# Two-layer transformer encoder with memory attention, dense FFN and routed experts

A Trainium2 kernel in raw Bass, and a series of changes to it. Each change is traced through the code, then its result is given.

The kernel is hand-synchronised: SP streams weights from HBM in numbered loads, and semaphores carry every order between engines. Each load lands in one of six `raw` slots, or, for the first `EARLY` expert loads, in the `early` buffer. ScalarE rounds it into `w_hi` and VectorE writes the remainder into `w_lo`, both rings of three slots, and TensorE multiplies with three split products. `landed` or `early_in` tells ScalarE that data is there, `cut_hi` and `cut_lo` follow the two cuts, and `w_used` frees a ring slot. In the expert part each hidden chunk is turned by TensorE, split into `at_hi` and `at_lo` by ScalarE and VectorE, and read by `expert_down`; a second round runs when an expert has more than `CAP` tokens.

## The inputs

The reference program's inputs, by name, type and shape:

~~~text
x: float32 [1, 256, 1024]
mem: float32 [1, 256, 1024]
norm_g: float32 [2, 4, 1024]
mem_norm_g: float32 [1024]
w_mem_kv: float32 [1024, 512]
a_w_in: float32 [1, 1024, 1536]
a_sink: float32 [1, 12]
a_w_out: float32 [1, 1024, 1024]
b_w_in: float32 [1, 1024, 2560]
b_lambda: float32 [1, 4, 64]
b_subln_g: float32 [1, 128]
b_w_out: float32 [1, 1024, 1024]
ffn_w_gate: float32 [1, 1024, 3584]
ffn_w_up: float32 [1, 1024, 3584]
ffn_w_down: float32 [1, 3584, 1024]
moe_w_router: float32 [1, 1024, 8]
moe_w_gate: float32 [1, 8, 1024, 3584]
moe_w_up: float32 [1, 8, 1024, 3584]
moe_w_down: float32 [1, 8, 3584, 1024]
~~~

## The kernel

This version passes the check below. Parts that the changes do not touch are left out, as marked.

~~~python
import math
from contextlib import ExitStack
import concourse.bass as bass
from concourse import mybir
F32 = mybir.dt.float32
F32R = mybir.dt.float32r
I32 = mybir.dt.int32
ACT = mybir.ActivationFunctionType
ALU = mybir.AluOpType
AX = mybir.AxisListType.X
P = 128
D = 1024
T = 256
TT = T // P
KC = D // P
HEAD = 64
MIX = 768
MEMW = 256
A_HEADS, A_KV = 12, 4
B_HEADS = 6
M_HEADS = 4
WINDOW = 128
DFF = 3584
FCH = 512
NCH = DFF // FCH
FT = FCH // P
NE = 8
EPS = 1e-6
CAP = P
ROUNDS = T // CAP
LAMBDA_INIT = 0.8 - 0.6 * math.exp(-0.3)
FAR = 1e32
SCALE = HEAD ** -0.5
RAW_SLOTS = 6
EARLY = 5
CUT_SLOTS = 3
FFN_H = 14
B_SLAB = 7 + 3 * NCH
MOE_H = 2 * (B_SLAB + 7)
ROUND_H = 6 * NCH * NE
def slopes(n):
    return [2.0 ** (-8.0 * (i + 1) / n) for i in range(n)]
GROUPS = ([("A", h, 0) for h in range(A_HEADS)] + [("M", h, 0) for h in range(M_HEADS)]
          + [("B", h, c) for h in range(B_HEADS) for c in range(2)] + [("M", h, 0) for h in range(M_HEADS)])
PHASES = [(0, A_HEADS + M_HEADS), (A_HEADS + M_HEADS, len(GROUPS))]
ITEM_OF = {}
for _g, (_k, _h, _c) in enumerate(GROUPS):
    if _k != "B" or _c == 1:
        ITEM_OF[_g] = len(ITEM_OF)
GROUP_OF = {v: g for g, v in ITEM_OF.items()}
PR = 4
def combines(g):
    return GROUPS[g][0] == "B" and GROUPS[g][2] == 1
def scaled_upto(g):
    return sum(not combines(i) for i in range(g + 1))
def combined_upto(g):
    return sum(combines(i) for i in range(g + 1))
# ... lines 58 to 64 left out
def build_encoder(nc, x, mem, norm_g, mem_norm_g, w_mem_kv, a_w_in, a_sink, a_w_out, b_w_in, b_lambda,
                  b_subln_g, b_w_out, ffn_gate, ffn_up, ffn_down, router, moe_gate, moe_up, moe_down, out):
    ctx = ExitStack()
    with ctx:
        def sb(name, shape, dt=F32):
            return ctx.enter_context(nc.sbuf_tensor(name, shape, dt))
        def sem(name):
            return ctx.enter_context(nc.semaphore(name))
        raw = sb("raw", [P, RAW_SLOTS, 4, 512])
        w_hi = sb("w_hi", [P, CUT_SLOTS, 4, 512], F32R)
        w_lo = sb("w_lo", [P, CUT_SLOTS, 4, 512], F32R)
        x_sb = sb("x_sb", [P, TT, D])
        tok = sb("tok", [P, TT, D])
        act_hi = sb("act_hi", [P, KC, T], F32R)
        act_lo = sb("act_lo", [P, KC, T], F32R)
        at_hi = sb("at_hi", [P, FT, T], F32R)
        at_lo = sb("at_lo", [P, FT, T], F32R)
        g_row = sb("g_row", [P, 2, D])
        ident = sb("ident", [P, P])
        ones = sb("ones", [P, P])
        before = sb("before", [P, P])
        slot_no = sb("slot_no", [P, P])
        ARENA = 14336
        arena = sb("arena", [P, ARENA])
        g_rows = sb("g_rows", [40, P])
        g_col = sb("g_col", [P, 40])
        router_sb = sb("router_sb", [P, KC, NE])
        router2 = sb("router2", [P, KC, 2 * NE], F32R)
        cell = sb("cell", [P, 2])
        sink = sb("sink", [P, A_HEADS])
        sink8 = sb("sink8", [P, A_HEADS])
        sub_g = sb("sub_g", [P, 1])
        small = sb("small", [P, 48])
        per_group = sb("per_group", [P, 7, PR, TT])
        rt = sb("rt", [P, 16, TT * NE])
# ... lines 100 to 103 left out
            def __init__(self):
                self.at = 0
# ... lines 106 to 158 left out
        bank = [ctx.enter_context(nc.psum_tensor(f"bank{i}", [P, 512], F32)) for i in range(8)]
# ... lines 160 to 196 left out
        MEM_N, A_N, FFN_N, B_N, MOE_N = range(5)
        row_gains = [norm_g[0, 1], norm_g[0, 3], norm_g[1, 1], norm_g[1, 2], norm_g[1, 3]]
        def t_job(c0, dst):
            return ("T", c0, dst)
        def r_jobs(c0, w, dst):
            return [("R", c0, w, t, dst(t)) for t in range(TT)]
# ... lines 203 to 222 left out
        TURNS = {s: n for n, s in enumerate(sorted(slabs))}
        A_PROJ, A_OUT = [1, 2, 3, 4], [5, 6]
        def first_bank(s):
            return 4 * ((TURNS[s] + (s in A_OUT)) % 2)
        B_PROJ, B_OUT = list(range(B_SLAB, B_SLAB + 5)), [B_SLAB + 5, B_SLAB + 6]
        def raw_at(c, turns=0):
            if isinstance(turns, int) and MOE_H <= c + 6 * turns < MOE_H + EARLY:
                i = c + 6 * turns - MOE_H
                return early[:, i, :, :], early_in[i], 16
            if (c + 6 * turns if isinstance(turns, int) else c + 6) >= MOE_H + EARLY:
                c -= EARLY
            slot = c % RAW_SLOTS
            return raw[:, slot, :, :], landed[slot], 16 * (c // RAW_SLOTS + 1) + 16 * turns
        def spread_bank(i):
            return (bank[7], score_bank(len(GROUPS) - 3), score_bank(len(GROUPS) - 2))[i]
        LAST_BANKS = [(1, 3), (0, 2)]
        def turn_bank(k, c):
            return bank[(0 if k == B_N else 4) + c // 2]
        def score_bank(g):
            return bank[(2, 3, 6)[(g - PHASES[g >= PHASES[1][0]][0]) % 3]]
        block = ctx.enter_context(nc.Block())
        @block.sync
        def _(sp):
            def load(h, c, src, view=None, moe=False):
                if moe and isinstance(h, int) and h < MOE_H + EARLY:
                    i = h - MOE_H
                    sp.wait_ge(sub_lo, B_HEADS // 2)
                    dst, here = early[:, i, :, :], early_in[i]
                else:
                    slot = (c - (EARLY if moe else 0)) % RAW_SLOTS
                    if not isinstance(h, int) or h >= RAW_SLOTS:
                        first = moe and isinstance(h, int) and h < MOE_H + EARLY + RAW_SLOTS
                        sp.wait_ge(cut_lo, h - (RAW_SLOTS - 1) - (EARLY if first else 0))
                    dst, here = raw[:, slot, :, :], landed[slot]
                if view is None:
                    dst = dst.rearrange("p a n -> p (a n)").rearrange("p (q n) -> p q n", q=2)
                else:
                    dst = dst[:, :, 0:view]
                sp.dma_start(dst, src).then_inc(here, 16)
            def load_cols(h, c, w, c0, width):
                v = w.rearrange("(k p) f -> p k f", p=P)
                for i in range(2):
                    load(h + i, c + i, v[:, 4 * i:4 * i + 4, c0:c0 + width], width)
            def load_chunk(h, c, w, j, moe=False):
                v = w.rearrange("(k p) (j f) -> j p k f", p=P, f=FCH)[j]
                for i in range(2):
                    load(h + i, c + i, v[:, 4 * i:4 * i + 4, :], FCH, moe)
            def load_down(h, c, w, j, moe=False):
                v = w.rearrange("(j q p) n -> j p q n", q=FT, p=P)[j]
                for i in range(2):
                    load(h + i, c + i, v[:, 2 * i:2 * i + 2, :], None, moe)
            def load_slab(s):
                w, c0, width, _ = slabs[s]
                load_cols(2 * s, 2 * s, w, c0, width)
            sp.dma_start(g_rows[0:8, :], mem_norm_g.rearrange("(c p) -> c p", p=P)).then_inc(gains_in, 16)
            for i in range(2):
                sp.dma_start(g_rows[8 + 16 * i:24 + 16 * i, :],
                             norm_g[i, 0:4:2, :].rearrange("a (c p) -> a c p", p=P)).then_inc(gains_in, 16)
            sp.dma_start(mem_sb, mem[0].rearrange("(t p) d -> p t d", p=P)).then_inc(mem_in, 16)
            load_slab(0)
            sp.dma_start(x_sb[:, :, :], x[0].rearrange("(t p) d -> p t d", p=P)).then_inc(x_in, 16)
            for s in range(1, 7):
                load_slab(s)
            load_chunk(FFN_H, FFN_H, ffn_gate[0], 0)
            load_chunk(FFN_H + 2, FFN_H + 2, ffn_up[0], 0)
            with sp.Fori(1, NCH) as j:
                c = FFN_H - 2
                load_chunk(c + 6 * j, c, ffn_gate[0], j)
                load_chunk(c + 6 * j + 2, c + 2, ffn_up[0], j)
                load_down(c + 6 * j + 4, c + 4, ffn_down[0], j - 1)
            load_down(FFN_H + 40, FFN_H + 40, ffn_down[0], NCH - 1)
            for s in B_PROJ + B_OUT:
                load_slab(s)
            def load_experts(base):
                c = MOE_H + base
                load_chunk(c, c, moe_gate[0, 0], 0, True)
                load_chunk(c + 2, c + 2, moe_up[0, 0], 0, True)
                c -= 2
                def chunk(h, e, j, e_down, j_down):
                    load_chunk(h, c, moe_gate[0, e], j, True)
                    load_chunk(h + 2, c + 2, moe_up[0, e], j, True)
                    load_down(h + 4, c + 4, moe_down[0, e_down], j_down, True)
                for j in (1, 2):
                    chunk(c + 6 * j, 0, j, 0, j - 1)
                with sp.Fori(3, NCH) as j:
                    chunk(c + 6 * j, 0, j, 0, j - 1)
                with sp.Fori(1, NE) as e:
                    chunk(c + 42 * e, e, 0, e - 1, NCH - 1)
                    with sp.Fori(1, NCH) as j:
                        chunk(c + 42 * e + 6 * j, e, j, e, j - 1)
                load_down(c + ROUND_H, c + ROUND_H, moe_down[0, NE - 1], NCH - 1, True)
            load_experts(0)
            sp.wait_ge(routed, 1)
            over = sp.value_load(over_i[0:1, 0:1], min_val=0, max_val=T)
            with sp.If(over > CAP):
                load_experts(ROUND_H)
            for t in range(TT):
                sp.wait_ge(res_done, 7 + t)
                sp.dma_start(out[0, t * P:(t + 1) * P, :], x_sb[:, t, :]).then_inc(stored, 16)
            sp.wait_ge(stored, 16 * TT)
        @block.gpsimd
        def _(pool):
            pool.dma_start(lam_in[:, :, :], b_lambda[0].unsqueeze(0).broadcast_to([P, 4, HEAD])).then_inc(consts_in, 16)
            pool.dma_start(sink[:, :], a_sink.broadcast_to([P, A_HEADS])).then_inc(consts_in, 16)
            pool.dma_start(sub_g[:, :], b_subln_g.rearrange("a p -> p a")).then_inc(consts_in, 16)
            pool.dma_start(router_sb[:, :, :], router[0].rearrange("(k p) e -> p k e", p=P)).then_inc(consts_in, 16)
            nc.gpsimd.memset(ident[:, :], 0.0).then_inc(pool_step, 1)
            nc.gpsimd.memset(ones[:, :], 1.0).then_inc(pool_step, 1)
            nc.gpsimd.iota(slot_no[:, :], [[1, P]], base=0, channel_multiplier=0,
                           allow_small_or_imprecise_dtypes=True).then_inc(consts, 1)
            for t in range(TT):
                nc.gpsimd.iota(rev[:, t, :], [[-1, NE]], base=NE, channel_multiplier=0,
                               allow_small_or_imprecise_dtypes=True).then_inc(consts, 1)
            nc.gpsimd.iota(dist_w[:, :, :], [[P, TT], [-1, T]], base=0, channel_multiplier=1,
                           allow_small_or_imprecise_dtypes=True).then_inc(consts, 1)
            pool.wait_ge(pool_step, 2)
            nc.gpsimd.affine_select(out=ident[:, :], in_=ident[:, :], compare_op=ALU.not_equal, fill=1.0,
                                    base=0, pattern=[[-1, P]], channel_multiplier=1).then_inc(consts, 1)
            nc.gpsimd.affine_select(out=before[:, :], in_=ones[:, :], compare_op=ALU.is_gt, fill=0.0,
                                    base=0, pattern=[[1, P]], channel_multiplier=-1).then_inc(consts, 1)
            pool.wait_ge(evac_act, TURNS[1] + 1)
            pool.wait_ge(evac_dve, TURNS[1] + 1)
            for i in range(2):
                pool.dma_start(kT[HEAD * i:HEAD * i + HEAD, 2:4, :],
                               kT[HEAD * (1 - i):HEAD * (1 - i) + HEAD, 0:2, :]).then_inc(k_swapped, 16)
            def load_gain(r):
                if r >= 2:
                    pool.wait_ge(res_done, 2 * (r - 1))
                pool.dma_start(g_row[:, r % 2, :], row_gains[r].unsqueeze(0).broadcast_to([P, D])).then_inc(g_in[r % 2], 16)
            load_gain(0)
            load_gain(1)
            def scale_probs(g):
                b = g % PR
                pool.wait_ge(inverted, scaled_upto(g))
                nc.gpsimd.tensor_scalar(p_buf[:, b, 1, :], p_buf[:, b, 1, :], inv[:, b, 1:2],
                                        None, ALU.mult).then_inc(scaled1, 1)
            def attention(phase):
                for g in range(*PHASES[phase]):
                    if not combines(g):
                        scale_probs(g)
            attention(0)
            pool.wait_ge(blk_done, 8)
            nc.gpsimd.memset(y[:, :, :], 0.0).then_inc(y_added, 1)
            load_gain(2)
            load_gain(3)
            attention(1)
            load_gain(4)
            nc.gpsimd.memset(y[:, :, :], 0.0).then_inc(y_acc, 1)
            pool.wait_ge(g_in[1], 32)
            pool.wait_ge(normed, 5 * TT)
            pool.wait_ge(turned, 20)
            for t in range(TT):
                nc.gpsimd.tensor_tensor(tok[:, t, :], tok[:, t, :], g_row[:, 1, :], ALU.mult).then_inc(rows_done, 1)
        @block.scalar
        def _(act):
            def cut(h, width=512):
                src, here, n = raw_at(h)
                ring = h % CUT_SLOTS
                act.wait_ge(here, n)
                if h >= CUT_SLOTS:
                    act.wait_ge(w_used, h - (CUT_SLOTS - 1))
                nc.scalar.activation(w_hi[:, ring, :, 0:width], src[:, :, 0:width],
                                     ACT.Copy).then_inc(cut_hi, 1)
# ... lines 386 to 392 left out
            def load_table(func):
                nc.scalar.activation(cell[:, 1:2], cell[:, 0:1], func)
            def width_of(h):
                return slabs[h // 2][2] if h // 2 in slabs else 512
            def cut_next(s):
                for h in (2 * s + 2, 2 * s + 3):
                    cut(h, width_of(h))
# ... lines 400 to 407 left out
            roots = [0]
            def squares_of(src, t):
                nc.scalar.activation(junk[:, t, :], src[:, t, :], ACT.Square,
                                     accum_out=ss[:, t:t + 1]).then_inc(squares, 1)
            def root_of(t0, t1):
                roots[0] += 1
                act.wait_ge(mean_sq, roots[0])
                nc.scalar.activation(root[:, t0:t1], ms[:, t0:t1], ACT.Sqrt).then_inc(rooted, 1)
            def norm(src, tiles_done=None):
                for t in range(TT):
                    if tiles_done:
# ... lines 419 to 458 left out
            def finish_block(v):
# ... lines 460 to 464 left out
                if GROUPS[GROUP_OF[v]][0] == "B":
# ... lines 466 to 468 left out
                    nc.scalar.activation(o_raw[:, h, :], src, ACT.Copy)
                    nc.scalar.activation(sq[:, h % 2, :], src, ACT.Square).then_inc(blk_hi, 1)
                else:
                    nc.scalar.activation(act_hi[:, u % 8, :], src, ACT.Copy).then_inc(blk_hi, 1)
            def attention(phase):
                g0, g1 = PHASES[phase]
# ... lines 475 to 489 left out
            def sub_his(i):
                act.wait_ge(sub_y, i + 1)
                nc.scalar.activation(act_hi[:, 2 * i:2 * i + 2, :], o_raw[:, 2 * i:2 * i + 2, :], ACT.Copy,
                                     scale=sub_gs).then_inc(sub_hi, 1)
            def first_chunk(c, n, tiles):
                cut(c + 3)
                silu(n, tiles, c)
                cut(c + 4)
                cut(c + 5)
            def silu(n, tiles, h):
                act.wait_ge(w_used, h + 2)
                if not isinstance(n, int) or n >= 1:
                    act.wait_ge(hid_done, n)
                for t in range(tiles):
                    last = nc.scalar.activation(sil[:, t, :], bank[t][:, :], ACT.Silu)
                last.then_inc(silu_done, 1)
            def hidden_hi(n, tiles, place=0):
                act.wait_ge(hid_turned, n + 1)
                for t in range(tiles):
                    last = nc.scalar.activation(at_hi[:, :, (place + t) * P:(place + t + 1) * P],
                                                bank[6 + t][:, :].rearrange("p (f t) -> p f t", f=FT), ACT.Copy)
                last.then_inc(at_hi_done, 1)
            def chunk(c, turns, n, tiles, extra=None, last_cut=True):
                cut_at(c + 2, turns)
                cut_at(c + 3, turns)
                silu(n, tiles, c + 6 * turns)
                hidden_hi(n - 1, tiles)
                cut_at(c + 4, turns)
                cut_at(c + 5, turns)
                if extra:
                    extra()
                cut_at(c + 6, turns)
                if last_cut:
                    cut_at(c + 7, turns)
# ... lines 524 to 562 left out
            cut(FFN_H + 42)
            act.wait_ge(y_added, 4 * NCH - 1)
            squares_of(y, 0)
            cut(FFN_H + 43)
            root_of(0, 1)
            act.wait_ge(y_added, 4 * NCH + 1)
            squares_of(y, 1)
            root_of(1, 2)
# ... lines 571 to 602 left out
            def expert_out(h):
                act.wait_ge(w_used, h + 1)
                nc.scalar.activation(y_e[:, 0:512], bank[4][:, :], ACT.Copy).then_inc(ye_act, 1)
            def copy_pickT(q):
                act.wait_ge(pick_ps, q + 1)
                nc.scalar.activation(pickT[:, :, :].rearrange("p a b -> p (a b)"), bank[7][:, 0:T],
                                     ACT.Copy).then_inc(pick_T, 1)
            def experts(r):
                c = MOE_H + r * ROUND_H
                n0 = NCH + r * NCH * NE
                q0 = r * NE
                gathered_hi(q0)
                first_chunk(c, n0, 1)
                c -= 2
                def rest(e):
                    if not isinstance(e, int) or e >= 1:
                        copy_pickT(q0 + e - 1)
                    chunk(c + 6, 7 * e, n0 + 7 * e + 1, 1)
                    with act.Fori(2, NCH - 1) as j:
                        chunk(c, 7 * e + j, n0 + 7 * e + j, 1)
                    last = isinstance(e, int) and e == NE - 1
                    chunk(c + 36, 7 * e, n0 + 7 * e + 6, 1,
                          (lambda: copy_pickT(q0 + e)) if last else (lambda: gathered_hi(q0 + e + 1)),
                          last_cut=not last)
                rest(0)
                with act.Fori(1, NE - 1) as e:
                    chunk(c, 7 * e, n0 + 7 * e, 1)
                    expert_out(c + 42 * e + 5)
                    rest(e)
                chunk(c, 7 * (NE - 1), n0 + 7 * (NE - 1), 1)
                expert_out(c + 42 * (NE - 1) + 5)
                rest(NE - 1)
                hidden_hi(n0 + NE * NCH - 1, 1, 1)
                cut(c + ROUND_H + 1)
                expert_out(c + ROUND_H + 1)
            experts(0)
            act.wait_ge(routed, 1)
            over = act.value_load(over_i[0:1, 0:1], min_val=0, max_val=T)
            with act.If(over > CAP):
                for h in range(3):
                    cut(MOE_H + ROUND_H + h)
                experts(1)
            load_table(ACT.Sqrt)
            act.wait_ge(y_final, 1)
            norm(y)
        @block.vector
        def _(dve):
            steps = [0]
            squares_seen = [0]
            def chained(ins):
                steps[0] += 1
                ins.then_inc(dve_step, 1)
                dve.wait_ge(dve_step, steps[0])
            def cut(c, turns=0, width=512):
                ring = c % CUT_SLOTS
                dve.wait_ge(cut_hi, c + 1 + 6 * turns)
                nc.vector.tensor_tensor(w_lo[:, ring, :, 0:width], raw_at(c, turns)[0][:, :, 0:width],
                                        w_hi[:, ring, :, 0:width].bitcast(F32), ALU.subtract).then_inc(cut_lo, 1)
            def width_of(h):
                return slabs[h // 2][2] if h // 2 in slabs else 512
            def cut_next(s):
                for h in (2 * s + 2, 2 * s + 3):
                    cut(h, 0, width_of(h))
# ... lines 666 to 673 left out
            def mean_of(t0, t1):
                nc.vector.tensor_scalar(ms[:, t0:t1], ss[:, t0:t1], 1.0 / D, EPS,
                                        ALU.mult, ALU.add).then_inc(mean_sq, 1)
            def mean_of_squares(t):
                squares_seen[0] += 1
                dve.wait_ge(squares, squares_seen[0])
                mean_of(t, t + 1)
            def inverse_of(t0, t1):
                roots_seen[0] += 1
                dve.wait_ge(rooted, roots_seen[0])
                chained(nc.vector.reciprocal(rstd[:, t0:t1], root[:, t0:t1]))
            def norm_rows(src):
                for t in range(TT):
                    mean_of_squares(t)
# ... lines 688 to 708 left out
            def y_gains(r, t):
                dve.wait_ge(g_in[r % 2], 16 * (r // 2 + 1))
                chained(nc.vector.tensor_tensor(tok[:, t, :], y[:, t, :], g_row[:, r % 2, :], ALU.mult))
            def residual(t):
                nc.vector.scalar_tensor_tensor(out=x_sb[:, t, :], in0=tok[:, t, :], scalar=rstd[:, t:t + 1],
                                               in1=x_sb[:, t, :], op0=ALU.mult,
                                               op1=ALU.add).then_inc(res_done, 1)
# ... lines 716 to 771 left out
            def finish_block(v):
# ... lines 773 to 777 left out
                else:
                    dve.wait_ge(blk_hi, u + 1)
                    nc.vector.tensor_tensor(act_lo[:, u % 8, :], bank[4 + u % 2][:, 0:T],
                                            act_hi[:, u % 8, :].bitcast(F32), ALU.subtract).then_inc(blk_done, 1)
            def second_cut(s):
                cut(2 * s + 3, 0, width_of(2 * s + 3))
# ... lines 784 to 805 left out
            def sub_rows(i):
                dve.wait_ge(sub_spread, i + 1)
                nc.vector.tensor_tensor(o_raw[:, 2 * i:2 * i + 2, :], o_raw[:, 2 * i:2 * i + 2, :],
                                        spread_bank(i)[:, :].rearrange("p (h t) -> p h t", h=2),
                                        ALU.mult).then_inc(sub_y, 1)
            def sub_los(i):
                dve.wait_ge(sub_hi, i + 1)
                dve.wait_ge(sub_y, i + 1)
                nc.vector.scalar_tensor_tensor(out=act_lo[:, 2 * i:2 * i + 2, :], in0=o_raw[:, 2 * i:2 * i + 2, :],
                                               scalar=sub_gs, in1=act_hi[:, 2 * i:2 * i + 2, :].bitcast(F32),
                                               op0=ALU.mult, op1=ALU.subtract).then_inc(sub_lo, 1)
            def hidden(n, tiles, h):
                dve.wait_ge(silu_done, n + 1)
                dve.wait_ge(w_used, h + 4)
                for t in range(tiles):
                    last = nc.vector.tensor_tensor(hid[:, t, :], bank[2 + t][:, :], sil[:, t, :], ALU.mult)
                last.then_inc(hid_done, 1)
            def hidden_lo(n, tiles, place=0):
                dve.wait_ge(at_hi_done, n + 1)
                for t in range(tiles):
                    last = nc.vector.tensor_tensor(at_lo[:, :, (place + t) * P:(place + t + 1) * P],
                                                   bank[6 + t][:, :].rearrange("p (f t) -> p f t", f=FT),
                                                   at_hi[:, :, (place + t) * P:(place + t + 1) * P].bitcast(F32),
                                                   ALU.subtract)
                last.then_inc(at_done, 1)
            def add_down(m, h, tile_done=None):
                for i in range(4):
                    t, f = i // 2, i % 2
                    if i < 3:
                        dve.wait_ge(down_ps, 3 * m + i + 1)
                    else:
                        dve.wait_ge(w_used, h + 1)
                    dst = y[:, t, 512 * f:512 * f + 512]
                    dve.wait_ge(y_added, 4 * m + i + 1)
                    nc.vector.tensor_tensor(dst, bank[4 + f][:, :], dst, ALU.add).then_inc(y_added, 1)
                    if i == 1 and tile_done:
                        tile_done()
            def chunk(c, turns, n, tiles, after_turn=None, after_hidden=None, down=None, last_cut=True):
                cut(c + 2, turns)
                cut(c + 3, turns)
                hidden_lo(n - 1, tiles)
                if after_turn:
                    after_turn()
                cut(c + 4, turns)
                cut(c + 5, turns)
                hidden(n, tiles, c + 6 * turns)
                if after_hidden:
                    after_hidden()
                cut(c + 6, turns)
                if down is not None:
                    add_down(down, c + 5 + 6 * turns)
                if last_cut:
                    cut(c + 7, turns)
            def first_chunk(c, n, tiles):
                for i in range(3, 6):
                    cut(c + i)
                hidden(n, tiles, c)
# ... lines 863 to 881 left out
            nc.vector.tensor_tensor(router2[:, :, NE:2 * NE], router_sb[:, :, :],
                                    router2[:, :, 0:NE].bitcast(F32), ALU.subtract).then_inc(act_step, 1)
            dve.wait_ge(consts, 6)
            chained(nc.vector.scalar_tensor_tensor(out=dist[:, :, :], in0=dist_w[:, :, :], scalar=-1.0,
# ... lines 886 to 897 left out
            def last_projection(s, g0):
                cut(2 * s + 2, 0, width_of(2 * s + 2))
                max_of(g0)
                max_of(g0 + 1)
                evacuate(s)
# ... lines 903 to 916 left out
            cut(FFN_H + 42)
            add_down(NCH - 1, FFN_H + 41, lambda: (dve.wait_ge(y_added, 4 * NCH - 1), y_gains(1, 0)))
            dve.wait_ge(y_added, 4 * NCH + 1)
            add_y(1)
            norm_rows(x_sb)
# ... lines 922 to 942 left out
            def per_expert(v):
                return v.unsqueeze(2).broadcast_to([P, TT, NE])
# ... lines 945 to 949 left out
            chained(nc.vector.tensor_tensor(logit, logit_parts[:, 1], r_tmp, ALU.add))
            def top(src, best, eq, first, mask):
                chained(nc.vector.reduce_max(best, src, AX))
                chained(nc.vector.tensor_tensor(eq, src, per_expert(best), ALU.is_equal))
# ... lines 954 to 959 left out
            top(logit2, m2, eq2, r2, mask2)
            nc.vector.tensor_tensor(m_d, m2, m1, ALU.subtract).then_inc(gap, 1)
            nc.vector.tensor_tensor(chosen, mask1, mask2, ALU.add).then_inc(chosen_done, 1)
            dve.wait_ge(gap_exp, 1)
# ... lines 964 to 971 left out
            def pick_rows(dst, e, done):
                for t in range(TT):
                    col = NE * t
                    last = nc.vector.tensor_scalar(dst[:, t, :], slot_no[:, :],
                                                   rt[:, 9, :][:, bass.ds(e + col, 1)],
                                                   rt[:, 8, :][:, bass.ds(e + col, 1)], ALU.is_equal, ALU.mult)
                last.then_inc(done, 1)
            def gathered_lo(q):
                for i in range(2):
                    dve.wait_ge(xe_hi, 2 * q + i + 1)
                    nc.vector.tensor_tensor(act_lo[:, 4 * i:4 * i + 4, 0:P],
                                            bank[1 + 2 * i][:, :].rearrange("p (c t) -> p c t", c=4),
                                            act_hi[:, 4 * i:4 * i + 4, 0:P].bitcast(F32),
                                            ALU.subtract).then_inc(xe_done, 1)
            def expert_out(h):
                dve.wait_ge(w_used, h + 1)
                nc.vector.tensor_copy(y_e[:, 512:1024], bank[5][:, :]).then_inc(ye_dve, 1)
# ... lines 989 to 997 left out
            def experts(r):
                c = MOE_H + r * ROUND_H
                n0 = NCH + r * NCH * NE
                q0 = r * NE
                gathered_lo(q0)
                first_chunk(c, n0, 1)
                c -= 2
                def rest(e):
                    prev = not isinstance(e, int) or e >= 1
                    q = q0 + e - 1
                    chunk(c + 6, 7 * e, n0 + 7 * e + 1, 1,
                          (lambda: add_scattered(q, e - 1, 0)) if prev else None,
                          (lambda: add_scattered(q, e - 1, 1)) if prev else None)
                    with dve.Fori(2, NCH - 1) as j:
                        chunk(c, 7 * e + j, n0 + 7 * e + j, 1)
                    last = isinstance(e, int) and e == NE - 1
                    chunk(c + 36, 7 * e, n0 + 7 * e + 6, 1,
                          (lambda: pick_rows(pick2, e, picked2)) if last else (lambda: pick_rows(pick, e + 1, picked)),
                          None if last else (lambda: gathered_lo(q0 + e + 1)), last_cut=not last)
                rest(0)
                with dve.Fori(1, NE - 1) as e:
                    chunk(c, 7 * e, n0 + 7 * e, 1)
                    expert_out(c + 42 * e + 5)
                    pick_rows(pick2, e - 1, picked2)
                    rest(e)
                chunk(c, 7 * (NE - 1), n0 + 7 * (NE - 1), 1)
                expert_out(c + 42 * (NE - 1) + 5)
                pick_rows(pick2, NE - 2, picked2)
                rest(NE - 1)
                hidden_lo(n0 + NE * NCH - 1, 1, 1)
                cut(c + ROUND_H + 1)
                expert_out(c + ROUND_H + 1)
                for t in range(TT):
                    add_scattered(q0 + NE - 1, NE - 1, t, LAST_BANKS[t])
                dve.wait_ge(y_acc, 2 * NE * (r + 1) + 1)
            pick_rows(pick, 0, picked)
            dve.wait_ge(pos_ps, 2)
            chained(nc.vector.tensor_copy(counts, bank[5][:, 0:NE]))
            chained(nc.vector.reduce_max(over_f, counts, AX))
            nc.vector.tensor_copy(over_i[:, :], over_f).then_inc(routed, 1)
            dve.wait_ge(routed, 1)
            cut(MOE_H + 2)
            over = dve.value_load(over_i[0:1, 0:1], min_val=0, max_val=T)
            experts(0)
            with dve.If(over > CAP):
                nc.vector.tensor_scalar(pos, pos, -float(CAP), None, ALU.add).then_inc(moved, 1)
                dve.wait_ge(moved, 1)
# ... lines 1045 to 1052 left out
        def _(pe):
            def three(o, l_hi, l_lo, r_hi, r_lo, start, stop):
                nc.tensor.matmul(o, l_hi, r_hi, start=start, stop=False)
                nc.tensor.matmul(o, l_hi, r_lo, start=False, stop=False)
                return nc.tensor.matmul(o, l_lo, r_hi, start=False, stop=stop)
            def project(s, k_ready=None, between=None):
                n = TURNS[s]
                if n >= 2:
# ... lines 1061 to 1063 left out
                for i in range(2):
                    h = 2 * s + i
                    ring = h % CUT_SLOTS
                    if k_ready is not None:
                        pe.wait_ge(act_done, 4 * k_ready + 2 * i + 2)
                    pe.wait_ge(cut_lo, h + 1)
                    for b, job in enumerate(jobs):
                        for a in range(4):
# ... lines 1072 to 1166 left out
            def attention(phase):
# ... lines 1168 to 1185 left out
                values(ITEM_OF[g1 - 1])
            def gate_or_up(h, c, first_bank, tiles, k_ready=None, rows_of=None):
                for i in range(2):
                    ring = (c + i) % CUT_SLOTS
                    if k_ready is not None:
                        pe.wait_ge(act_done, 4 * k_ready + 2 * i + 2)
                    if rows_of is not None:
                        pe.wait_ge(xe_done, 2 * rows_of + i + 1)
                    pe.wait_ge(cut_lo, h + i + 1)
                    for t in range(tiles):
                        for a in range(4):
# ... lines 1197 to 1201 left out
                return last
            def turn_hidden(n, tiles):
                pe.wait_ge(hid_done, n + 1)
                for t in range(tiles):
# ... lines 1206 to 1209 left out
            def dense_down(h, c, n):
                pe.wait_ge(at_done, n + 1)
                pe.wait_ge(cut_lo, h + 2)
                for i in range(4):
                    t, f = i // 2, i % 2
                    pe.wait_ge(y_added, 4 * n + max(i, 1))
                    for a in range(FT):
                        ring = (c + a // 2) % CUT_SLOTS
                        col = (a % 2) * D + 512 * f
                        r_hi, r_lo = (m[:, ring, :, :].rearrange("p a n -> p (a n)")[:, col:col + 512]
                                      for m in (w_hi, w_lo))
                        last = three(bank[4 + f][:, :], at_hi[:, a, t * P:(t + 1) * P], at_lo[:, a, t * P:(t + 1) * P],
                                     r_hi, r_lo, a == 0, a == FT - 1)
                        if i == 3 and a % 2 == 1:
                            last.then_inc(w_used, 1)
                    if i < 3:
                        last.then_inc(down_ps, 1)
            def expert_down(h, c, n, first, last_chunk, between=None, place=0):
                pe.wait_ge(at_done, n + 1)
                for i in range(2):
                    ring = (c + i) % CUT_SLOTS
                    pe.wait_ge(cut_lo, h + i + 1)
                    for a in range(2):
                        for f in range(2):
                            col = a * D + 512 * f
                            r_hi, r_lo = (m[:, ring, :, :].rearrange("p a n -> p (a n)")[:, col:col + 512]
                                          for m in (w_hi, w_lo))
                            last = three(bank[4 + f][:, :], at_hi[:, 2 * i + a, place * P:(place + 1) * P],
                                         at_lo[:, 2 * i + a, place * P:(place + 1) * P],
                                         r_hi, r_lo, first and i == 0 and a == 0, last_chunk and i == 1 and a == 1)
                    last.then_inc(w_used, 1)
                    if between and i == 0:
                        between()
            pe.wait_ge(consts, 6)
            pe.wait_ge(gains_in, 16 * 3)
            nc.tensor.transpose(bank[0][:, 0:40], g_rows[:, :], ident[0:40, 0:40]).then_inc(g_turned, 1)
            pe.wait_ge(g_turned, 2)
            turn_rows(0)
            project(0, 0, lambda: (pe.wait_ge(act_done, 4), turn_rows(1)))
            pe.wait_ge(act_done, 8)
            for s in A_PROJ[:-1]:
# ... lines 1251 to 1297 left out
            nc.tensor.matmul(bank[1][:, NE:2 * NE], ones[:, :], ch[0], start=True, stop=False)
            nc.tensor.matmul(bank[1][:, NE:2 * NE], before[:, :], ch[1], start=False, stop=True).then_inc(pos_ps, 1)
            nc.tensor.matmul(bank[5][:, 0:NE], ones[:, :], ch[0], start=True, stop=False)
            nc.tensor.matmul(bank[5][:, 0:NE], ones[:, :], ch[1], start=False, stop=True).then_inc(pos_ps, 1)
            pe.wait_ge(rows_done, 2)
            def gather(q):
# ... lines 1304 to 1316 left out
            def scatter(q, t, banks=(1, 3)):
                if t == 0:
                    pe.wait_ge(pick_T, q + 1)
                    pe.wait_ge(ye_act, q + 1)
                    pe.wait_ge(ye_dve, q + 1)
                elif banks[0] == 1:
                    pe.wait_ge(y_acc, 2 * q + 2)
                for f in range(2):
                    last = nc.tensor.matmul(bank[banks[f]][:, :], pickT[:, t, :], y_e[:, 512 * f:512 * f + 512],
                                            start=True, stop=True)
                last.then_inc(scattered, 1)
            def experts(r):
                c = MOE_H + r * ROUND_H
                n0 = NCH + r * NCH * NE
                q0 = r * NE
                if r >= 1:
                    pe.wait_ge(y_acc, 2 * q0 + 1)
                gather(q0)
                pe.wait_ge(silu_done, n0)
                gate_or_up(c, c, 0, 1, rows_of=q0)
                gate_or_up(c + 2, c + 2, 2, 1)
                c -= 2
                def chunk(h, n, first=False, last=False, mid=None, late=None, rows_of=None, in_down=None):
                    pe.wait_ge(silu_done, n)
                    gate_or_up(h, c, 0, 1, rows_of=rows_of)
                    turn_hidden(n - 1, 1)
                    if mid:
                        mid()
                    gate_or_up(h + 2, c + 2, 2, 1)
                    if late:
                        late()
                    expert_down(h + 4, c + 4, n - 1, first, last, in_down)
                def rest(e):
                    prev = not isinstance(e, int) or e >= 1
                    q = q0 + e - 1
                    if prev:
                        turn_pick(q)
                    chunk(c + 42 * e + 6, n0 + 7 * e + 1, True, False,
                          (lambda: scatter(q, 0)) if prev else None,
                          (lambda: scatter(q, 1)) if prev else None)
                    with pe.Fori(2, NCH - 1) as j:
                        chunk(c + 42 * e + 6 * j, n0 + 7 * e + j)
                    last = isinstance(e, int) and e == NE - 1
                    def next_rows():
                        if prev:
                            pe.wait_ge(y_acc, 2 * q + 3)
                        gather(q0 + e + 1)
                    if last:
                        chunk(c + 42 * e + 36, n0 + 7 * e + 6, late=lambda: turn_pick(q0 + e),
                              in_down=lambda: turn_hidden(n0 + 7 * e + 6, 1))
                    else:
                        chunk(c + 42 * e + 36, n0 + 7 * e + 6, late=next_rows)
                rest(0)
                with pe.Fori(1, NE - 1) as e:
                    chunk(c + 42 * e, n0 + 7 * e, last=True, rows_of=q0 + e)
                    rest(e)
                e = NE - 1
                chunk(c + 42 * e, n0 + 7 * e, last=True, rows_of=q0 + e)
                rest(e)
                expert_down(c + ROUND_H, c + ROUND_H, n0 + NE * NCH - 1, False, True, place=1)
                for t in range(TT):
                    scatter(q0 + NE - 1, t, LAST_BANKS[t])
            experts(0)
            pe.wait_ge(routed, 1)
            over = pe.value_load(over_i[0:1, 0:1], min_val=0, max_val=T)
            with pe.If(over > CAP):
                experts(1)
_INS = ['x', 'mem', 'norm_g', 'mem_norm_g', 'w_mem_kv', 'a_w_in', 'a_sink', 'a_w_out', 'b_w_in', 'b_lambda',
        'b_subln_g', 'b_w_out', 'ffn_w_gate', 'ffn_w_up', 'ffn_w_down', 'moe_w_router', 'moe_w_gate', 'moe_w_up',
        'moe_w_down']
_OUTS = [((1, T, D), 'float32')]
def kernel(**inputs):
    import numpy as _np
    import concourse.bacc as _bacc
    from concourse import mybir as _mybir
    from concourse.bass_utils import run_bass_kernel_spmd as _run
    nc = _bacc.Bacc("TRN2", target_bir_lowering=False, num_devices=1)
    arrays, args = {}, []
    for name in _INS:
        a = _np.ascontiguousarray(inputs[name])
        arrays[f"in_{name}_dram"] = a
        args.append(nc.dram_tensor(f"in_{name}_dram", a.shape, _mybir.dt.from_np(a.dtype), kind="ExternalInput").ap())
    for i, (shape, dtype) in enumerate(_OUTS):
        dt = _mybir.dt.from_np(_np.dtype(dtype))
        args.append(nc.dram_tensor(f"out_{i}_dram", shape, dt, kind="ExternalOutput").ap())
# ... lines 1402 to 1405 left out
~~~

## The check

Each version is built for the chip and then run in the instruction-level simulator with its race detector on. The run must end, and the outputs must be finite and agree with the reference within bounds. A version can fail by a data race (a PSUM bank conflict among them), a semaphore race, a deadlock, NaN or inf, wrong values, a read of memory that it has not written, or a refusal by the build. The simulator fills memory that was never written with NaN and refuses most reads of bytes that still belong to an earlier tile.

## Change 1, to the kernel above

~~~diff
--- before.py
+++ after.py
@@ -251,8 +251,7 @@
                 else:
                     slot = (c - (EARLY if moe else 0)) % RAW_SLOTS
                     if not isinstance(h, int) or h >= RAW_SLOTS:
-                        first = moe and isinstance(h, int) and h < MOE_H + EARLY + RAW_SLOTS
-                        sp.wait_ge(cut_lo, h - (RAW_SLOTS - 1) - (EARLY if first else 0))
+                        sp.wait_ge(cut_lo, h - (RAW_SLOTS - 1) - (EARLY if moe == "first" else 0))
                     dst, here = raw[:, slot, :, :], landed[slot]
                 if view is None:
                     dst = dst.rearrange("p a n -> p (a n)").rearrange("p (q n) -> p q n", q=2)
@@ -263,11 +262,11 @@
                 v = w.rearrange("(k p) f -> p k f", p=P)
                 for i in range(2):
                     load(h + i, c + i, v[:, 4 * i:4 * i + 4, c0:c0 + width], width)
-            def load_chunk(h, c, w, j, moe=False):
+            def load_chunk(h, c, w, j, moe=None):
                 v = w.rearrange("(k p) (j f) -> j p k f", p=P, f=FCH)[j]
                 for i in range(2):
                     load(h + i, c + i, v[:, 4 * i:4 * i + 4, :], FCH, moe)
-            def load_down(h, c, w, j, moe=False):
+            def load_down(h, c, w, j, moe=None):
                 v = w.rearrange("(j q p) n -> j p q n", q=FT, p=P)[j]
                 for i in range(2):
                     load(h + i, c + i, v[:, 2 * i:2 * i + 2, :], None, moe)
~~~

The change makes `load` subtract `EARLY` from its `cut_lo` wait only when `moe == "first"`, and gives `load_chunk` and `load_down` the default `moe=None`. Two things are to be checked: whether every `cut_lo` count `load` waits for can be reached without the load it holds back, and whether each refill of a `raw` slot still follows the cuts that read its old contents.

`load_experts` still passes `True` as `moe`, which never equals `"first"`, so every wait of `load` on `cut_lo` is now for `h - 5`. `MOE_H` is 70 and loads 70 to 74 still go to `early`, so only loads 75 to 80 change: their counts rise from 65..70 to 70..75. VectorE's `cut` adds one per load, so 75 stands for cuts 0 to 74, whose data comes from loads 0 to 74, all issued by SP before load 75. Cut 74 also needs `w_used` at 72, which is weights 0 to 71, and `first_chunk` cuts 73 and 74 before 75. No count depends on a load that it holds back.

Loads 75 to 80 take slots 4, 5, 0, 1, 2, 3, last filled by loads 64 to 69. Those cuts bring `cut_lo` to 65..70, below the new waits of 70..75. From load 81 on, the slot's old content is load `h - 6`, whose cut makes the count `h - 5`. `cut` on VectorE waits for `cut_hi`, so `cut_lo` covers ScalarE's read too. For the other loads `None` is as false as `False`.

Verdict: it passes the check.

Result: the version passed the check.

## Change 2, to the kernel above

~~~diff
--- before.py
+++ after.py
@@ -295,22 +295,22 @@
                 load_slab(s)
             def load_experts(base):
                 c = MOE_H + base
-                load_chunk(c, c, moe_gate[0, 0], 0, True)
-                load_chunk(c + 2, c + 2, moe_up[0, 0], 0, True)
+                start = "later" if base else "early"
+                load_chunk(c, c, moe_gate[0, 0], 0, start)
+                load_chunk(c + 2, c + 2, moe_up[0, 0], 0, start)
                 c -= 2
-                def chunk(h, e, j, e_down, j_down):
-                    load_chunk(h, c, moe_gate[0, e], j, True)
-                    load_chunk(h + 2, c + 2, moe_up[0, e], j, True)
-                    load_down(h + 4, c + 4, moe_down[0, e_down], j_down, True)
-                for j in (1, 2):
-                    chunk(c + 6 * j, 0, j, 0, j - 1)
-                with sp.Fori(3, NCH) as j:
+                def chunk(h, e, j, e_down, j_down, moe="later"):
+                    load_chunk(h, c, moe_gate[0, e], j, moe)
+                    load_chunk(h + 2, c + 2, moe_up[0, e], j, moe)
+                    load_down(h + 4, c + 4, moe_down[0, e_down], j_down, moe)
+                chunk(c + 6, 0, 1, 0, 0, "later" if base else "first")
+                with sp.Fori(2, NCH) as j:
                     chunk(c + 6 * j, 0, j, 0, j - 1)
                 with sp.Fori(1, NE) as e:
                     chunk(c + 42 * e, e, 0, e - 1, NCH - 1)
                     with sp.Fori(1, NCH) as j:
                         chunk(c + 42 * e + 6 * j, e, j, e, j - 1)
-                load_down(c + ROUND_H, c + ROUND_H, moe_down[0, NE - 1], NCH - 1, True)
+                load_down(c + ROUND_H, c + ROUND_H, moe_down[0, NE - 1], NCH - 1, "later")
             load_experts(0)
             sp.wait_ge(routed, 1)
             over = sp.value_load(over_i[0:1, 0:1], min_val=0, max_val=T)
~~~

The change passes the strings "early", "first" and "later" as `moe` in `load_experts`, and moves the j = 2 chunk into the `sp.Fori` loop. Two things are to be checked: whether `load` sends each string's loads to the buffer and semaphore that `raw_at` names, and whether the j = 2 loads, with `h` no longer an int, wait on a sufficient and reachable `cut_lo` count.

`load` tests `moe` only for truth, and all three strings are true, so `h` still decides. Loads 70 to 73 carry `"early"` and load 74, first of the j = 1 chunk, carries `"first"`; all five are ints below 75 and go to `early[:, 0..4]`, the range `raw_at` names. Every later load subtracts `EARLY` from `c`. Load 80 now comes from the loop with `c` of 68, slot 63 % 6 = 3. `raw_at(80)` gives 75 % 6 = 3 and a count of 208: slot 3 took twelve loads up to 69, and load 80 is the thirteenth. In the second round `h` starts at 406, so all loads go to `raw`.

For j = 2, `h` is a loop expression, `first` is false, and loads 80 to 85 wait for 75 to 80. Load 80 overwrites load 69, whose cut makes count 70. Loads 81 to 85 overwrite 75 to 79, whose cuts make 76 to 80. Each wait covers only cuts of loads through `h - 6`, which SP issued earlier. `sp.Fori(2, NCH)` makes five trips, loads 80 to 109, and the next expert starts at 110.

Verdict: it passes the check.

Result: the version passed the check.

## Change 3, to the kernel above

~~~diff
--- before.py
+++ after.py
@@ -503,10 +503,10 @@
                 for t in range(tiles):
                     last = nc.scalar.activation(sil[:, t, :], bank[t][:, :], ACT.Silu)
                 last.then_inc(silu_done, 1)
-            def hidden_hi(n, tiles, place=0):
+            def hidden_hi(n, tiles):
                 act.wait_ge(hid_turned, n + 1)
                 for t in range(tiles):
-                    last = nc.scalar.activation(at_hi[:, :, (place + t) * P:(place + t + 1) * P],
+                    last = nc.scalar.activation(at_hi[:, :, t * P:(t + 1) * P],
                                                 bank[6 + t][:, :].rearrange("p (f t) -> p f t", f=FT), ACT.Copy)
                 last.then_inc(at_hi_done, 1)
             def chunk(c, turns, n, tiles, extra=None, last_cut=True):
@@ -632,7 +632,7 @@
                 chunk(c, 7 * (NE - 1), n0 + 7 * (NE - 1), 1)
                 expert_out(c + 42 * (NE - 1) + 5)
                 rest(NE - 1)
-                hidden_hi(n0 + NE * NCH - 1, 1, 1)
+                hidden_hi(n0 + NE * NCH - 1, 1)
                 cut(c + ROUND_H + 1)
                 expert_out(c + ROUND_H + 1)
             experts(0)
@@ -820,13 +820,12 @@
                 for t in range(tiles):
                     last = nc.vector.tensor_tensor(hid[:, t, :], bank[2 + t][:, :], sil[:, t, :], ALU.mult)
                 last.then_inc(hid_done, 1)
-            def hidden_lo(n, tiles, place=0):
+            def hidden_lo(n, tiles):
                 dve.wait_ge(at_hi_done, n + 1)
                 for t in range(tiles):
-                    last = nc.vector.tensor_tensor(at_lo[:, :, (place + t) * P:(place + t + 1) * P],
+                    last = nc.vector.tensor_tensor(at_lo[:, :, t * P:(t + 1) * P],
                                                    bank[6 + t][:, :].rearrange("p (f t) -> p f t", f=FT),
-                                                   at_hi[:, :, (place + t) * P:(place + t + 1) * P].bitcast(F32),
-                                                   ALU.subtract)
+                                                   at_hi[:, :, t * P:(t + 1) * P].bitcast(F32), ALU.subtract)
                 last.then_inc(at_done, 1)
             def add_down(m, h, tile_done=None):
                 for i in range(4):
@@ -1024,7 +1023,7 @@
                 expert_out(c + 42 * (NE - 1) + 5)
                 pick_rows(pick2, NE - 2, picked2)
                 rest(NE - 1)
-                hidden_lo(n0 + NE * NCH - 1, 1, 1)
+                hidden_lo(n0 + NE * NCH - 1, 1)
                 cut(c + ROUND_H + 1)
                 expert_out(c + ROUND_H + 1)
                 for t in range(TT):
@@ -1224,7 +1223,7 @@
                             last.then_inc(w_used, 1)
                     if i < 3:
                         last.then_inc(down_ps, 1)
-            def expert_down(h, c, n, first, last_chunk, between=None, place=0):
+            def expert_down(h, c, n, first, last_chunk, between=None):
                 pe.wait_ge(at_done, n + 1)
                 for i in range(2):
                     ring = (c + i) % CUT_SLOTS
@@ -1234,8 +1233,7 @@
                             col = a * D + 512 * f
                             r_hi, r_lo = (m[:, ring, :, :].rearrange("p a n -> p (a n)")[:, col:col + 512]
                                           for m in (w_hi, w_lo))
-                            last = three(bank[4 + f][:, :], at_hi[:, 2 * i + a, place * P:(place + 1) * P],
-                                         at_lo[:, 2 * i + a, place * P:(place + 1) * P],
+                            last = three(bank[4 + f][:, :], at_hi[:, 2 * i + a, 0:P], at_lo[:, 2 * i + a, 0:P],
                                          r_hi, r_lo, first and i == 0 and a == 0, last_chunk and i == 1 and a == 1)
                     last.then_inc(w_used, 1)
                     if between and i == 0:
@@ -1373,7 +1371,7 @@
                 e = NE - 1
                 chunk(c + 42 * e, n0 + 7 * e, last=True, rows_of=q0 + e)
                 rest(e)
-                expert_down(c + ROUND_H, c + ROUND_H, n0 + NE * NCH - 1, False, True, place=1)
+                expert_down(c + ROUND_H, c + ROUND_H, n0 + NE * NCH - 1, False, True)
                 for t in range(TT):
                     scatter(q0 + NE - 1, t, LAST_BANKS[t])
             experts(0)
~~~

The change removes `place`, so the last hidden chunk of a round uses columns 0:P of `at_hi` and `at_lo` like every other. Two things are to be checked: whether the final `expert_down` reads the columns that the last `hidden_hi` and `hidden_lo` write, and whether those writes start only after the preceding `expert_down`, which calls `turn_hidden` midway, has finished reading them.

In the first round `n0` is 7, so the last hidden chunk is number 7 + 56 - 1 = 62. `hidden_hi` and `hidden_lo` write it to columns 0:P of all four slices of `at_hi` and `at_lo`. The final `expert_down` waits for `at_done` of 63 and reads columns 0:P, so readers and writers name the same bytes.

In an ordinary chunk `turn_hidden(n - 1, 1)` stands after the previous `expert_down`, and the Trainium skill's page "TensorE: Matmul & The Clock Gate" states that matmuls complete in program order. The last chunk differs: `expert_down` for chunk 61 calls `turn_hidden` for chunk 62 as `between`, after `i == 0`. Its half `i == 1` is still to come, twelve matmuls reading slices 2 and 3 of `at_hi` and `at_lo` in columns 0:P.

`hidden_hi` waits only for `hid_turned` of 63, and the `w_used` increment after the second half is not in its wait. ScalarE can overwrite slices 2 and 3 of `at_hi` while TensorE still reads chunk 61 there. `hidden_lo` has the same fault on `at_lo`, met later because it waits for `at_hi_done`.

Verdict: it fails with a data race.

Result: the version failed with a data race.

~~~text
RaceCondition: Single-core race (core 0)
WRITE(at_hi) without proper synchronization with prior op READ(at_hi) which is PE instruction #6805, but this WRITE is only synchronized with PE instructions through #6800.
Prior Instruction I-7235 :  PE Matmult out=[dt.float32@bank5_set:[[512, 128], [1, 512]]] in=[dt.float32r@w_lo_set+2560:[[6144, 128], [1, 512]], dt.float32r@at_hi_set+512:[[1024, 128], [1, 128]]] start_tensor_calc=False stop_tensor_calc=False tile_size=(128, 128) tile_position=(0, 0) 
Current Instruction I-1722 : ACT Activation wait:S[hid_turned]>=63 out=[dt.float32r@at_hi_set:[[1024, 128], [256, 4], [1, 128]]] in=[dt.float32@bank6_set:[[512, 128], [1, 512]], 0, 1, 0] func=ActivationFunctionType.Copy  update:S[at_hi_done]++1
~~~
